# A change to a kernel

A Trainium2 kernel in raw Bass. Each change is traced through the code before it is run; then its result is given, and at the end why.

## The inputs

From the reference program:

~~~python
D_MODEL = 1024
BATCH = 1
SEQ = 512
DEPTH = 2
CHUNK = 64
Q_BLOCK = 128
D_MIX = D_MODEL
N_GROUPS = 4
GROUP_WIDTH = D_MIX // N_GROUPS
HEAD_DIM = 64
GROUP_HEADS = GROUP_WIDTH // HEAD_DIM
MLA_Q_LORA = D_MODEL // 4
MLA_KV_LORA = D_MODEL // 8
MLA_NOPE = HEAD_DIM
MLA_ROPE = HEAD_DIM // 2
MLA_V = HEAD_DIM
ROPE_BASE = 10000.0
DIFF_QK = HEAD_DIM // 2
IDX_HEADS = 8
IDX_DIM = 32
TOPK_MAX = 256
CONV_WIDTH = 3
NUM_BUCKETS = 32
MAX_DISTANCE = 128
N_BIAS_HEADS = 2 * GROUP_HEADS + GROUP_HEADS
NORM_EPS = 1e-6
NEG = -1e30
IN_COLS = sum(w for _, w in IN_SPLITS)
DEPTH_2 = 1
MIX_WIDTH = D_MODEL
N_HEADS = MIX_WIDTH // HEAD_DIM
N_HEADS_B = N_HEADS // 4
N_HEADS_A = N_HEADS - N_HEADS_B
WIDTH_A = N_HEADS_A * HEAD_DIM
WIDTH_B = N_HEADS_B * HEAD_DIM
DILATED_PATTERNS = ((128, 1), (512, 4), (2048, 16))
DIL_BLOCK = 128
MOBA_BLOCK = 256
MOBA_TOPK = 3
MOBA_QCHUNK = 64
N_MEM = 256
CROSS_HEADS = 4
CROSS_HEAD_DIM = D_MODEL // CROSS_HEADS
REL_BUCKETS = 32
def setup_inputs(seed=0):
    out = dict(first_inputs(seed))
    for name, value in second_inputs(seed + 1).items():
        if name != "x":
            out[name + "_2"] = value
    return out
def setup_inputs(seed=0):
    import zlib
    import numpy as np
    out = dict(_drawn_inputs(seed))
    spreads = {}
    factors = {'mla_qa_g': 8.0,
     'mla_kva_g': 7.48,
     'g_out_b_2': 3.321,
     'g_cross_2': 8.0,
     'g_mem_2': 8.0,
     'g_ffn2_2': 3.751}
    for name, (base, spread) in spreads.items():
        noise = np.random.default_rng([zlib.crc32(name.encode()), seed]).standard_normal(out[name].shape)
        drawn = base * np.exp(spread * noise) if base else spread * noise
        out[name] = __import__('jax').numpy.asarray(drawn.astype(out[name].dtype))
    for name, factor in factors.items():
        out[name] = (out[name] * factor).astype(out[name].dtype)
    return out
~~~

## The kernel

This version passes the check below. Parts that the changes do not touch are left out, as marked.

~~~python
from contextlib import ExitStack
import numpy as np
import concourse.bass as bass
from concourse import mybir
P = 128
S = 512
D = 1024
KC = D // P
NT = S // P
NQB = S // P
DEPTH = 2
CHUNK = 64
# ... lines 13 to 15 left out
MEM = 256
HD = 64
EPS = 1e-6
# ... lines 19 to 26 left out
P_NORM, P_QA, P_KVA, P_SUBLN, P_CONV, P_LINIT, P_LCOMP, P_LAM = 0, 8, 10, 11, 12, 18, 19, 20
N_PAR = P_LAM + 4 * 32
# ... lines 29 to 37 left out
ACT = mybir.ActivationFunctionType
BIAS_JOB, XT_JOB = 0, 4
PRE_JOBS = 12
# ... lines 41 to 61 stand in the diff
PREP = {}
# ... lines 63 to 69 stand in the diff
    ("Q1", "MT0", "K1", "MT1", "MT2", "VT1", "MT3", "VN1"),
    ("MSUM", "Q2", "K2", "VT2", "MROOT", "VN2"),
    ("Q3", "K3", "VT3", "KV0", "VN3", "KV1"),
# ... lines 73 to 80 left out
MIX_JOB = {name: FFN1_JOB + FFN_JOBS + n for n, name in enumerate(MIX_ORDER)}
MIX_TAKE = [name for name in MIX_ORDER if name[:2] not in ("VN", "MT", "MS", "MR")]
MIX_SLOT = {name: PAIR_AT + n for n, name in enumerate(MIX_TAKE)}
# ... lines 84 to 120 left out
LAYER_SM, LAYER_GR, LAYER_PAIRS = 64, 48, 6
LOOK = 3
SUM_CHUNK = 4
STEPS, B_STEPS, C_STEP = 32, 16, 24
FILL_STEPS = STEPS + 2
QB_ORDER = (0, 3, 1, 2)
def step_qb(s):
    return QB_ORDER[s // 2 % 4 if s < B_STEPS else s % 4]
# ... lines 129 to 132 left out
def attention_cost(s):
    blocks = 0.0
    if s < STEPS:
        blocks += (0.33 if s < B_STEPS or s >= C_STEP else 0.44) * (step_qb(s) + 1)
    if 2 <= s:
        blocks += (0.25 if s - 2 < B_STEPS else 0.46) * (step_qb(s - 2) + 1)
    return blocks
def fill_plan():
    pieces = []
    for name in FILLERS:
        if name in SLOT_OF:
            pieces += [(name, k, 0.68) for k in range(KC)]
        else:
            pieces.append((name, 0, {"UQ": 2.9, "UK": 1.5, "UV": 1.5, "VN": 0.5, "SS": 0.5, "SR": 1.0}[name[:2]]))
    level = (sum(p[2] for p in pieces) + sum(attention_cost(s) for s in range(FILL_STEPS))) / FILL_STEPS
    plan, s, spent = [[] for _ in range(FILL_STEPS)], 0, 0.0
    for name, k, cost in pieces:
        while s < FILL_STEPS - 1 and spent + cost / 2 > (s + 1) * level - sum(attention_cost(t) for t in range(s + 1)):
# ... lines 151 to 156 stand in the diff
ENDED = [[name for name in FILLERS if END[name] == s] for s in range(FILL_STEPS)]
O_STEP = (10, 18, 22, 26, 30, 34)
SQUARE_STEP = O_STEP[1] + 1
SUBLN_OUT = END["SR1"]
# ... lines 161 to 167 stand in the diff
          6: max(END["GT6"], END["DH0"]) + 3, 7: max(END["GT7"], END["DH1"]) + 3}
Y_ORDER = sorted(range(KC), key=lambda c: (Y_HIGH[c], c))
assert Y_ORDER.index(2) < Y_ORDER.index(3) < Y_ORDER.index(6) < Y_ORDER.index(7) and max(Y_HIGH.values()) < LAST_STEP
MIX_STEPS = 4 * KC
def mix_plan():
    plan = [[] for _ in range(MIX_STEPS)]
    for w, names in enumerate(MIX_WINDOWS):
        pieces = []
# ... lines 176 to 183 left out
        level, s, spent = (sum(p[2] for p in pieces) + sum(costs)) / 4, 0, 0.0
        for name, k, cost in pieces:
# ... lines 186 to 194 left out
R_NORM, R_LATENT, R_SUBLN, LAYER_ROOTS = 0, 1, 2, 3
# ... lines 196 to 201 left out
def width(qb):
    return (qb + 1) * P
# ... lines 204 to 210 left out
def build(nc, x, wstream, params, gains, tab1, tab2, hot1, hot2, rope, ident_in, mem, lines1, lines2, out):
    ctx = ExitStack()
    with ctx:
# ... lines 214 to 220 left out
        def sem(name):
            return ctx.enter_context(nc.semaphore(name))
# ... lines 223 to 226 left out
        turned = [bank("turned0"), bank("turned1")]
# ... lines 228 to 240 left out
        par = sb("par", [P, N_PAR])
# ... lines 242 to 244 left out
        ms = sb("ms", [P, 16])
        prob = sb("prob", [P, 4, S])
        sq = prob
        negmax = sb("negmax", [P, 4])
        rowsum = sb("rowsum", [P, 4])
        rrow = sb("rrow", [P, 4])
# ... lines 251 to 256 left out
        at = [0]
        def view(*shape):
            n = int(np.prod(shape))
            v = arena[:, at[0]:at[0] + n]
            at[0] += n
            assert at[0] <= ARENA
            if len(shape) == 1:
                return v
            return v.rearrange("p (a b) -> p a b", b=shape[1])
# ... lines 266 to 273 left out
        bqT, bkT, cqT, ckT = view(2, S), view(2, S), view(2, S), view(2, S)
        cqn, ckvn = cqT, ckT[:, 0, :]
        vA, vBC = view(NT, 4 * HD), view(NT, 8 * HD)
        dBC = view(4, S)
        dB, dC = dBC[:, 0:2, :], dBC[:, 2:4, :]
        dU = tmp
        index = view(NQB - 1, S)
        relu = dBC
        cbias = view(4, S)
# ... lines 283 to 288 stand in the diff
        at[0] = 0
        xnat = view(NT, D)
        linebuf, hotbuf, tabbuf = view(2, FW), view(2, FW), view(2, 16)
        at[0] = 0
        bias2 = view(N_B2 + 1, S)
        qT2, kT2, v2 = view(2, S), view(2, S), view(2, S)
        vT2 = tanh
        at2 = at[0]
        memnat, memT, memN = view(2, D), view(KC, MEM), view(KC, MEM)
# ... lines 298 to 300 left out
        at[0] = at2
# ... lines 302 to 315 left out
        job_free = [sem("job_free0"), sem("job_free1")]
        sq_ready, sq_added, sum_done = sem("sq_ready"), sem("sq_added"), sem("sum_done")
        mean_ready, root_ready = sem("mean_ready"), sem("root_ready")
        spread_ready, spread_done = sem("spread_ready"), sem("spread_done")
# ... lines 320 to 326 left out
        topk_step = sem("topk_step")
        mask_ready, cbias_ready = sem("mask_ready"), sem("cbias_ready")
        krope_moved, krope_step, kA_ready = sem("krope_moved"), sem("krope_step"), sem("kA_ready")
# ... lines 330 to 335 stand in the diff
        min_ready, exp_ready = sem("min_ready"), sem("exp_ready")
        rrow_ready, scaled_ready = sem("rrow_ready"), sem("scaled_ready")
        rrow_step = sem("rrow_step")
# ... lines 339 to 347 left out
        xg_ready, final_turned, out_saved = sem("xg_ready"), sem("final_turned"), sem("out_saved")
        onat_ready = [sem("onat_ready0"), sem("onat_ready1")]
        UNITS = layer_units()
# ... lines 351 to 356 stand in the diff
        def layer_job(L, name):
            return L * LAYER_JOBS + (PRE_JOBS + JOB[name])
        def bank_of(name):
            return (PRE_JOBS + JOB[name]) % 2
        def uses(L, name):
            return L * (LAYER_JOBS // 2) + (PRE_JOBS + JOB[name]) // 2
        def wait_out(eng, L, *names):
            for b in range(2):
                last = max((JOB[name] for name in names if bank_of(name) == b), default=None)
                if last is not None:
                    eng.wait_ge(job_free[b], uses(L, JOBS[last]) + 1)
        def wait_out2(eng, *jobs):
            for j in jobs:
                eng.wait_ge(job_free[j % 2], j // 2 + 1)
        def slot_used(eng, n):
            for at, j0, parts in ((FFN1_AT, FFN1_JOB, 0), (FFN2_AT, FFN2_JOB, 2 * KC)):
                if at <= n < at + 2 * FC:
                    eng.wait_ge(job_done, j0 + n - at + 1)
# ... lines 375 to 387 left out
        def _(sp):
# ... lines 389 to 401 left out
            sp.dma_start(ropes[HD:HD + 32, :, :], rope).then_inc(bias1_loaded, 16)
            def load(n, s):
                src = wstream[n] if isinstance(n, int) else wstream[bass.ds(n, 1)].rearrange("a p n -> p (a n)")
                sp.dma_start(ring[:, s, :], src).then_inc(wload[s], 16)
            with sp.Fori(0, DEPTH) as L:
                for i in range(LAYER_SLOTS):
                    sp.wait_ge(job_done, layer_job(L, JOBS[SLOT_JOB[i]]) + 1)
# ... lines 409 to 438 left out
        def _(pool):
# ... lines 440 to 443 left out
            pool.memset(halves[0:HD, 0:1], 1.0).then_inc(ones_set, 1)
            pool.memset(halves[HD:P, 1:2], 1.0).then_inc(ones_set, 1)
            def root(n):
                pool.tensor_tensor(ms[:, 0:n], ms[:, 0:n], mhalf[:, 0:n], ALU.pow).then_inc(root_ready, 1)
# ... lines 448 to 469 left out
            def layer(L):
                def prepare_after(name):
                    for i in PREP.get(name, ()):
                        if on_pool(i):
                            make_low(i % RING, i % 2, L * LAYER_SPLIT + (split_no(i) + 1))
                def after_low(i):
                    pool.wait_ge(pool_lo_ready, L * POOL_LOWS + (low_no(i) + 1))
                rows = slice(HD, HD + 32)
                prepare_after("KI")
                after_low(SLOT_OF["CQ0"])
                pool.wait_ge(krope_moved, L + 1)
                for n in range(2):
# ... lines 482 to 490 stand in the diff
                after_low(SLOT_OF["BK1"])
                pool.wait_ge(relu_ready, L * IDX_UNITS + IDX_UNITS)
                for h in range(4):
                    pool.tensor_tensor(kA[rows, h, :], krope[rows, 0, :], krope[rows, 1, :], ALU.add).then_inc(kA_ready, 1)
                pool.wait_ge(kA_ready, L * 4 + 4)
                def q_rope(h, low):
                    after_low(low)
                    wait_out(pool, L, f"UQ{h}")
# ... lines 499 to 501 left out
                    pool.tensor_tensor(qA[rows, h, :], qA[rows, h, :], swq[rows, h, :], ALU.add).then_inc(qA_ready, 1)
                    pool.wait_ge(qA_ready, L * 4 + (h + 1))
                def c_bias(a):
                    n = cbias_users.index(a)
                    branch, pair, qb, h, m = UNITS[a]
                    if n == 0:
                        pool.wait_ge(mask_ready, L * 3 + 3)
                        pool.wait_ge(job_done, layer_job(L, "SS1") + 1)
                    if n >= 4:
                        pool.wait_ge(min_ready, L * LAYER_SM + (cbias_users[n - 4] + 1))
                    pool.tensor_tensor(cbias[:, n % 4, 0:width(qb)], index[:, qb - 1, 0:width(qb)],
                                       rising(bias1[:, 8 + 2 * pair + h, :], width(qb)), ALU.add).then_inc(cbias_ready, 1)
                for s in range(FILL_STEPS):
                    for name in ENDED[s]:
                        prepare_after(name)
                        if name == "SS1":
                            wait_out(pool, L, "SS0", "SS1")
# ... lines 519 to 530 left out
            for c in range(1, KC - 1):
# ... lines 532 to 534 left out
                pool.tensor_tensor(sqg[0], sqg[0], sqg_of(c), ALU.add).then_inc(sqg_added, 1)
# ... lines 536 to 568 left out
        def _(pe):
# ... lines 570 to 631 left out
            with pe.Fori(0, DEPTH) as L:
                def bank_free(name):
                    pe.wait_ge(job_free[bank_of(name)], uses(L, name))
# ... lines 635 to 652 left out
                def in_job(name, there=None):
                    for k in range(KC):
                        in_chunk(name, k, there)
# ... lines 656 to 659 left out
                def turn_v(n):
                    b = proj[bank_of(f"VN{n}")]
                    bank_free(f"VN{n}")
                    wait_out(pe, L, f"VT{n}")
                    for t in range(NT):
                        mm = pe.transpose(b[:, t * P:(t + 1) * P], vstage[:, n % 2, t * P:(t + 1) * P], ident[:, :])
# ... lines 666 to 672 stand in the diff
                for t in range(NT):
                    mm = pe.matmul(proj[bank_of("WI")][:, 8 * t:8 * (t + 1)], wT[:, t * P:(t + 1) * P], ident[0:8, 0:8],
                                   start=True, stop=True)
                mm.then_inc(job_done, 1)
                def idx_pair(n):
# ... lines 678 to 681 left out
                    for p, (q, k) in enumerate(((idx_hi, idx_hi), (idx_hi, idx_lo), (idx_lo, idx_hi))):
                        for i in range(2):
                            h, qb = idx_unit(n + i)
                            r = 32 * (h % 4)
                            mm = pe.matmul(score[i][:, 0:width(qb)], rounded(q[r:r + 32, h // 4, qb * P:(qb + 1) * P]),
                                           rounded(k[r:r + 32, 2, 0:width(qb)]), start=(p == 0), stop=(p == 2))
                            if p == 2:
                                mm.then_inc(idx_done, 1)
                for n, name in enumerate(IDX_JOBS):
                    for k in range(KC):
# ... lines 692 to 698 stand in the diff
                mm.then_inc(latsum_done, 1)
                in_job("VT0")
# ... lines 701 to 716 stand in the diff
                def up_v(half):
                    w, b = raw_slot("UV"), proj[bank_of(f"UV{half}")]
                    bank_free(f"UV{half}")
                    for t in range(2):
                        tok = (2 * half + t) * P
                        mm = pe.matmul(b[:, t * 256:(t + 1) * 256], ckvn[:, tok:tok + P], w[:, 0:2 * P], start=True, stop=True)
# ... lines 723 to 752 left out
                def scores(s):
                    if s == 0:
                        pe.wait_ge(relu_ready, L * IDX_UNITS + IDX_UNITS)
                        wait_out(pe, L, "BQ0", "BK0")
                    else:
                        pe.wait_ge(min_ready, L * LAYER_SM + 2 * s)
                    if s == B_STEPS // 2:
                        wait_out(pe, L, "BQ1", "BK1")
                    if s == B_STEPS:
                        pe.wait_ge(qA_ready, L * 4 + 4)
                        pe.wait_ge(kA_ready, L * 4 + 4)
                        wait_out(pe, L, "UK0", "UK1")
                    if s == C_STEP:
                        wait_out(pe, L, "SQ0", "SK0")
                    if s == C_STEP + 4:
                        wait_out(pe, L, "SQ1", "SK1")
                    for b in range(2):
                        branch, pair, qb, h, m = UNITS[2 * s + b]
                        q, W = slice(qb * P, (qb + 1) * P), width(qb)
# ... lines 772 to 780 left out
                        pe.matmul(score[b][:, 0:W], lhsT, rhs, start=True, stop=True).then_inc(score_done, 1)
                def turn(s):
                    qb = step_qb(s)
                    if s == 0:
                        pe.wait_ge(latent_ready, L * 3 + 3)
                    pe.wait_ge(scaled_ready, L * LAYER_SM + (2 * s + 2))
# ... lines 787 to 793 left out
                def pv(s):
# ... lines 795 to 799 left out
                    if g % 8 == 1:
                        if o >= 2:
                            pe.wait_ge(o_free[o % 2], L * 3 + (o // 2))
                        if branch == "A":
                            wait_out(pe, L, "UV0", "UV1")
                        else:
                            wait_out(pe, L, f"VN{pair + 2 * (branch == 'C')}")
# ... lines 807 to 824 left out
                def out_chunks(c, chunks, wait=False):
                    name = f"OUT{c}"
                    i = SLOT_OF[name]
                    if chunks[0] == Y_ORDER[0]:
                        bank_free(name)
                        parts_ready(i)
                    mm = products(proj[bank_of(name)][:, :], i % RING, i % 2, chunks, yhi, ylo, chunk_of,
                                  first=(chunks[0] == Y_ORDER[0]), last=(chunks[-1] == Y_ORDER[-1]),
# ... lines 833 to 841 stand in the diff
            def bank2(j):
                pe.wait_ge(job_free[j % 2], j // 2)
                return proj[j % 2]
# ... lines 845 to 848 left out
            def h_there(norm):
                def there(k):
                    if k == SUM_CHUNK:
                        norm_sum(norm)
                        if norm == N_FIRST:
# ... lines 854 to 856 left out
                            add_squares(turned[0], NT, sqg_of(KC - 1)).then_inc(sumg_done, 1)
                    pe.wait_ge(h_ready, H_OF[norm] * KC + k + 1)
                return there
            def ffn(j0, n0, norm, r):
                s0 = low_no(n0)
                def up_jobs(i, first=False):
                    for s in range(4):
                        j = j0 + s
                        pe.wait_ge(job_free[j % 2], i * 2 + j // 2)
# ... lines 866 to 868 left out
                        if first and s == 0:
                            norm_spread(r)
                            if r == R_FIRST:
                                spread_roots(turned[0], spread[0][:, NT:2 * NT, :]).then_inc(R1_ready, 1)
# ... lines 873 to 876 left out
                with pe.Fori(0, 2) as i:
                    for c in range(4):
                        j = j1 + c
                        pe.wait_ge(job_free[j % 2], i * 2 + j // 2)
# ... lines 881 to 898 left out
            def kv_chunk(name, k):
                j, n, at = MIX_JOB[name], int(name[2:]), MIX_SLOT[name]
# ... lines 901 to 1060 left out
        def _(act):
# ... lines 1062 to 1065 left out
            act.dma_start(par[:, :], params[0]).then_inc(par_loaded, 16)
            for n, heads in enumerate((N_B1, N_B2)):
                for half in range(2):
                    j = BIAS_JOB + 2 * n + half
                    act.wait_ge(job_done, j + 1)
                    act.activation(linebuf[0:heads, n, half * (FW // 2):(half + 1) * (FW // 2)],
                                   proj[j % 2][0:heads, 0:FW // 2], ACT.Copy, scale=-1.0).then_inc(job_free[j % 2], 1)
# ... lines 1073 to 1076 left out
            def high(src, dst, ready, scale=1.0):
                act.activation(rounded(dst), src, ACT.Copy, scale=scale).then_inc(ready, 1)
# ... lines 1079 to 1095 left out
                    if c == SUM_CHUNK + 1:
                        second()
                    high(xT[:, c, :], hhi[:, c, :], hh_ready, gain_of(c))
# ... lines 1099 to 1108 stand in the diff
                    act.wait_ge(pv_done, pvs)
                act.activation(pT[:, g % 4, 0:W], turned[g % 2][:, 0:W], ACT.Copy).then_inc(turn_out, 1)
            act.wait_ge(wload[0], 16)
# ... lines 1112 to 1115 left out
            with act.Fori(0, DEPTH) as L:
                def take(name):
                    act.wait_ge(job_done, layer_job(L, name) + 1)
                    return proj[bank_of(name)]
                def prepare_after(name):
                    for i in PREP.get(name, ()):
                        act.wait_ge(wload[i % RING], L * (16 * LAYER_SLOTS // RING) + 16 * (i // RING + 1))
                        before = max(k for k in range(i) if k not in RAW and k % 2 == i % 2)
                        act.wait_ge(job_done, layer_job(L, JOBS[SLOT_JOB[before]]) + 1)
                        make_high(i % RING, i % 2)
# ... lines 1126 to 1129 left out
                act.wait_ge(job_done, layer_job(L, "QI0"))
                high_h(lambda c: par[:, P_NORM + c:P_NORM + c + 1], L,
                       lambda: act.wait_ge(job_free[bank_of("OUT7")], uses(L - 1, "OUT7") + 1), second_slot)
                copy_R(L * 2 + 1)
                for n, name in enumerate(("QI0", "QI1", "KI")):
                    prepare_after(name)
                    wait_out(act, L, name)
                    high(qidxT[:, n, :] if n < 2 else kidxT, idx_hi[:, n, :], idx_hi_ready)
# ... lines 1138 to 1147 stand in the diff
                    for n in range(per * i, per * (i + 1)):
                        qb = idx_unit(n)[1]
                        act.wait_ge(idx_done, L * IDX_UNITS + (n + 1))
# ... lines 1151 to 1158 stand in the diff
                def copy_v(n):
# ... lines 1160 to 1168 stand in the diff
                    act.activation(qA[0:96, h, :], src[0:96, :], ACT.Copy, scale=-(96 ** -0.5))
                    act.activation(swq[HD:HD + 32, h, :], src[96:P, :], ACT.Copy, scale=-(96 ** -0.5)).then_inc(job_free[bank_of(name)], 1)
                def copy_up_k(pair):
                    name = f"UK{pair}"
                    src = take(name)
                    act.activation(kA[0:HD, 2 * pair, :], src[0:HD, :], ACT.Copy)
                    act.activation(kA[0:HD, 2 * pair + 1, :], src[HD:P, :], ACT.Copy).then_inc(job_free[bank_of(name)], 1)
                def copy_up_v(half):
                    name = f"UV{half}"
                    src = take(name)
                    act.activation(vA[:, 2 * half:2 * half + 2, :], src[:, :].rearrange("p (t c) -> p t c", c=256), ACT.Copy)\
                        .then_inc(job_free[bank_of(name)], 1)
# ... lines 1181 to 1193 left out
                for s in range(LAST_STEP):
                    if 2 <= s < FILL_STEPS:
                        for g in step_groups(s - 2):
                            W = width(step_qb(s - 2))
                            act.wait_ge(turn_done, L * LAYER_GR + (g + 1))
                            if g >= 4:
                                act.wait_ge(pv_done, L * LAYER_GR + (g - 3))
# ... lines 1201 to 1207 stand in the diff
                                gate(int(name[2]))
                    if s == SQUARE_STEP:
                        for pair in range(2):
                            act.wait_ge(o_free[pair], L * 3 + 1)
                            act.activation(oBsq[:, pair, :], oB[:, pair, :], ACT.Square).then_inc(oBsq_ready, 1)
                    if s < FILL_STEPS:
# ... lines 1214 to 1228 left out
                act.dma_start(par[:, :], params[bass.ds(L + 1, 1)].rearrange("a p n -> p (a n)")).then_inc(par_loaded, 16)
# ... lines 1230 to 1251 left out
            def ffn(j0, n0, f, norm):
                def up_jobs(i):
                    for s in range(2):
                        j = j0 + 2 * s
                        prepare_up(i, 2 * s)
                        act.wait_ge(job_free[j % 2], i * 2 + (j // 2 + 1))
# ... lines 1258 to 1283 left out
            def kv_copy(n):
                j = MIX_JOB[f"KV{n}"]
                act.wait_ge(job_done, j + 1)
                if n < KC:
                    dst, src = ckT2[:, n, :], proj[j % 2][:, 0:MEM]
                else:
                    dst = cv2[:, :, (n - KC) * P:(n - KC + 1) * P]
                    src = proj[j % 2][:, 0:MEM].rearrange("p (t c) -> p t c", c=P)
# ... lines 1292 to 1380 left out
        def _(dve):
# ... lines 1382 to 1393 left out
            def mean_squares(src, parts):
                for to, src_at, n, size in parts:
                    ins = dve.tensor_scalar(ms[:, to:to + n], src[:, src_at:src_at + n], 1.0 / size, EPS, ALU.mult, ALU.add)
                return ins
            def spread_diag(r, to, columns):
                dve.wait_ge(root_ready, r + 1)
                for i, c in enumerate(columns):
                    ins = dve.tensor_scalar(to[:, i, :], ident[:, :], ms[:, c:c + 1], None, ALU.mult)
# ... lines 1402 to 1418 left out
            def row_rsum(n, i, times=None):
                dve.wait_ge(exp_ready, n)
                r = rrow[:, i:i + 1]
                if times is None:
                    dve.reciprocal(r, rowsum[:, i:i + 1]).then_inc(rrow_ready, 1)
                    return
                factor, count = times
                dve.reciprocal(r, rowsum[:, i:i + 1]).then_inc(rrow_step, 1)
                dve.wait_ge(rrow_step, count)
                dve.tensor_tensor(r, r, factor, ALU.mult).then_inc(rrow_ready, 1)
            def row_scale(n, i, W):
                dve.wait_ge(rrow_ready, n)
                dve.tensor_scalar(prob[:, i, 0:W], prob[:, i, 0:W], rrow[:, i:i + 1], None, ALU.mult).then_inc(scaled_ready, 1)
            def residual(j_done, j, c, scale):
                dve.wait_ge(job_done, j_done)
                dve.scalar_tensor_tensor(xT[:, c, :], proj[j % 2][:, :], scale, xT[:, c, :], ALU.mult, ALU.add)\
                    .then_inc(job_free[j % 2], 1)
# ... lines 1436 to 1439 left out
            for c in range(KC):
                j = XT_JOB + c
                dve.wait_ge(job_done, j + 1)
                dve.tensor_copy(xT[:, c, :], proj[j % 2][:, :]).then_inc(job_free[j % 2], 1)
# ... lines 1444 to 1447 left out
            with dve.Fori(0, DEPTH) as L:
                def prepare_after(name):
                    for i in PREP.get(name, ()):
                        if not on_pool(i):
                            make_low(i % RING, i % 2, L * LAYER_SPLIT + (split_no(i) + 1))
                def take(name):
                    dve.wait_ge(job_done, layer_job(L, name) + 1)
                    return proj[bank_of(name)]
                def out_of(name, dst, scale=1.0):
                    scaled(dst, take(name)[:, :], R[:, :], scale).then_inc(job_free[bank_of(name)], 1)
# ... lines 1458 to 1460 left out
                for i in range(2):
                    a = P_LAM + 64 * i
                    dve.tensor_tensor_reduce(lamtmp[:, 32 * i:32 * i + 32],
                                             par[:, a:a + 32], par[:, a + 32:a + 64], 1.0, 0.0,
                                             ALU.mult, ALU.add, lam[:, i:i + 1]).then_inc(lam_step, 1)
                dve.wait_ge(R_ready, L + 1)
                def low_idx(n):
                    src = qidxT[:, n, :] if n < 2 else kidxT
                    dve.wait_ge(idx_hi_ready, L * 3 + (n + 1))
                    dve.tensor_tensor(rounded(idx_lo[:, n, :]), src, idx_hi[:, n, :], ALU.subtract).then_inc(idx_lo_ready, 1)
                for n, name in enumerate(("QI0", "QI1", "KI")):
                    out_of(name, qidxT[:, n, :] if n < 2 else kidxT)
                    prepare_after(name)
                    if n:
                        low_idx(n - 1)
                low_idx(2)
                src = take("KR")
# ... lines 1478 to 1485 stand in the diff
                    for n in range(per * i, per * (i + 1)):
                        h, qb = idx_unit(n)
                        W = width(qb)
                        dve.wait_ge(relu_ready, L * IDX_UNITS + (n + 1))
                        w = widx[:, qb, h:h + 1]
                        if n < NQB - 1:
                            dve.tensor_scalar(index[:, qb - 1, 0:W], relu[:, n % 4, 0:W], w, None, ALU.mult).then_inc(idx_added, 1)
                        else:
# ... lines 1494 to 1507 stand in the diff
                dve.tensor_tensor(lam[:, 4:5], lam[:, 3:4], lam[:, 2:3], ALU.subtract).then_inc(lam_ready, 1)
                dve.tensor_tensor(lam[:, 6:7], par[:, P_SUBLN:P_SUBLN + 1], par[:, P_LCOMP:P_LCOMP + 1], ALU.mult).then_inc(lam_ready, 1)
                dve.wait_ge(lam_ready, L * 3 + 2)
                dve.tensor_tensor(lam[:, 5:6], lam[:, 4:5], par[:, P_LINIT:P_LINIT + 1], ALU.subtract).then_inc(lam_ready, 1)
# ... lines 1512 to 1523 stand in the diff
                    dve.memset(turnstile[:, 0:1], 0.0)
                    for qb in range(1, NQB):
                        row = index[:, qb - 1, 0:width(qb)]
                        if n % 2 == 0:
# ... lines 1528 to 1533 stand in the diff
                        dve.tensor_scalar(index[:, qb - 1, 0:width(qb)], index[:, qb - 1, 0:width(qb)], TAKEN / 2, NEG,
                                          ALU.is_gt, ALU.mult).then_inc(mask_ready, 1)
                def bias_of(a):
                    branch, pair, qb, h, m = UNITS[a]
                    if a in cbias_users:
                        return cbias[:, cbias_users.index(a) % 4, 0:width(qb)]
                    tile = {"A": N_B1, "B": 4 * pair + 2 * h + m, "C": 8 + 2 * pair + h}[branch]
                    return rising(bias1[:, tile, :], width(qb))
                def row_mins(s):
                    scores_there(L * LAYER_SM + (2 * s + 2), L * LAYER_GR + groups_before(s - 1) if s >= 2 else None)
# ... lines 1544 to 1546 left out
                    for b in range(2):
                        row_min((2 * s + b) % 4, width(step_qb(s)), score[b], bias_of(2 * s + b))
                def row_scales(s):
                    i, W = 2 * s % 4, width(step_qb(s))
# ... lines 1551 to 1564 stand in the diff
                    for b in range(2):
                        dve.tensor_scalar(prob[:, i + b, 0:W], prob[:, i + b, 0:W], rrow[:, i + b:i + b + 1], None, ALU.mult)\
                            .then_inc(scaled_ready, 1)
# ... lines 1568 to 1586 left out
                def conv(i, part):
# ... lines 1588 to 1593 left out
                    if part == 1:
                        dve.wait_ge(conv_step, s0 + 1)
                        dve.tensor_scalar(dC[:, i, :], dU[:, i, :], w[2], None, ALU.mult).then_inc(conv_step, 1)
                        for late in (1, 2):
                            dve.wait_ge(conv_step, s0 + (1 + late))
                            dve.scalar_tensor_tensor(dC[:, i, late:S], dU[:, i, 0:S - late], w[2 - late], dC[:, i, late:S],
                                                     ALU.mult, ALU.add).then_inc(conv_step, 1)
# ... lines 1601 to 1608 stand in the diff
                            ins = spread_diag(L * LAYER_ROOTS + R_SUBLN, spread[pair][:, NT * h:NT * (h + 1), :],
                                              [8 * pair + 2 * t + h for t in range(NT)])
                    ins.then_inc(spread_ready, 1)
                def subln_out(pair):
                    name = f"SR{pair}"
                    dve.scalar_tensor_tensor(oB[:, pair, :], oB[:, pair, :], lam[:, 6:7], take(name)[:, :],
                                             ALU.mult, ALU.mult).then_inc(job_free[bank_of(name)], 1)
# ... lines 1616 to 1664 left out
            def ffn(j0, n0, f, next_norm):
# ... lines 1666 to 1691 left out
                def low_inner(c, s):
                    dve.wait_ge(inner_split, c + (f * FC + 1))
                    at = (lambda t: t[:, c, :]) if isinstance(c, int) else \
# ... lines 1695 to 1750 left out
            def row_scales2(s):
                i, W = 2 * s % 4, width(QB_ORDER[s % 4])
# ... lines 1753 to 1758 left out
            def row_mins2(s):
                pair, W = s // 4, width(QB_ORDER[s % 4])
# ... lines 1761 to 1843 left out
def _layer_slots(w_in, w_uq, w_ukv, w_out):
# ... lines 1845 to 1847 left out
    p, at = {}, 0
# ... lines 1849 to 1881 left out
def kernel(**inputs):
# ... lines 1883 to 1928 left out
    aps = [nc.dram_tensor(k, v.shape, F32, kind="ExternalInput").ap() for k, v in arrays.items()]
    aps += [nc.dram_tensor(k, (n, FW), F32, kind="Internal").ap() for k, n in (("lines1", N_B1), ("lines2", N_B2))]
    aps.append(nc.dram_tensor("out", (S, D), F32, kind="ExternalOutput").ap())
# ... lines 1932 to 1934 left out
~~~

## The check

Each version is built for the chip and then run in the instruction-level simulator with its race detector on. The run must end, and the outputs must be finite and agree with the reference within bounds. A version can fail by a data race, a semaphore race, a deadlock, NaN or inf, wrong values, a read of memory that it has not written, or a refusal by the build. The simulator fills memory that was never written with NaN and refuses most reads of bytes that still belong to an earlier tile.

## Change 1, to the kernel above

~~~diff
--- before.py
+++ after.py
@@ -41,21 +41,22 @@
 STREAM = ("QI0", "QI1", "KI", "KR", "CQ0", "CQ1", "CKV", "BQ0", "BQ1", "BK0", "BK1", "SQ0", "SQ1", "SK0", "SK1",
           "VT0", "VT1", "VT2", "VT3", "GT0", "GT1", "GT2", "GT3", "UQ", "UK", "UV", "GT4", "GT5", "GT6", "GT7",
           "DB0", "DB1", "DC0", "DC1", "DH0", "DH1") + tuple(f"OUT{c}" for c in range(KC))
-TAKE = ("QI0", "QI1", "KI", "KR", "CQ0", "CQ1", "CKV", "BQ0", "BK0", "VT0", "BQ1", "BK1", "VT1", "UQ", "UK", "UV",
+TAKE = ("QI0", "QI1", "KI", "KR", "CQ0", "CQ1", "CKV", "BQ0", "BK0", "VT0", "BQ1", "BK1", "VT1", "UK", "UV", "UQ",
         "GT0", "GT1", "GT2", "GT3", "DB0", "VT2", "DB1", "VT3", "SQ0", "SK0", "SQ1", "SK1", "DC0", "DC1",
         "GT4", "GT5", "DH0", "DH1", "GT6", "GT7") + tuple(f"OUT{c}" for c in range(KC))
-FILLERS = ("BQ1", "BK1", "VT1", "UQ0", "VN1", "UQ1", "UQ2", "UQ3", "UK0", "UK1", "UV0", "UV1", "GT0", "GT1", "GT2", "GT3",
+FILLERS = ("BQ1", "VN0", "BK1", "VT1", "UK0", "UQ0", "UK1", "UQ1", "UV0", "UQ2", "UV1", "UQ3", "GT0", "VN1", "GT1", "GT2", "GT3",
            "DB0", "VT2", "DB1", "VN2", "VT3", "SQ0", "VN3", "SK0", "SQ1", "SK1", "SS0", "SS1", "DC0", "DC1", "SR0", "SR1",
            "GT4", "GT5", "DH0", "DH1", "GT6", "GT7")
-JOBS = ("QI0", "QI1", "KI", "KR", "WI", "CQ0", "CQ1", "CKV", "BQ0", "BK0", "VT0", "VN0") + FILLERS \
+JOBS = ("QI0", "QI1", "KI", "KR", "CQ0", "WI", "CQ1", "CKV", "BQ0", "BK0", "VT0") + FILLERS \
     + tuple(f"OUT{c}" for c in range(KC))
 JOB = {name: n for n, name in enumerate(JOBS)}
 J_OUT, LAYER_JOBS = JOB["OUT0"], len(JOBS)
-IDX_JOBS = ("CQ0", "CQ1", "CKV", "BQ0")
+LATENTS = ("CQ0", "CQ1", "CKV")
+IDX_JOBS = ("CQ1", "CKV", "BQ0", "BK0")
 TAKE_FROM = [STREAM.index(name) for name in TAKE]
 SLOT_OF = {name: i for i, name in enumerate(TAKE)}
 SLOT_JOB = [JOB[{"UQ": "UQ3", "UK": "UK1", "UV": "UV1"}.get(name, name)] for name in TAKE]
-RAW = tuple(SLOT_OF[name] for name in ("UQ", "UK", "UV"))
+RAW = tuple(SLOT_OF[name] for name in ("UK", "UV", "UQ"))
 LAYER_SPLIT = LAYER_SLOTS - len(RAW)
 LAYER_POOL = [i for i in range(4, SLOT_OF["OUT0"]) if i not in RAW]
 POOL_LOWS = len(LAYER_POOL)
@@ -63,7 +64,7 @@
 for _i in range(2, LAYER_SLOTS + 2):
     if _i not in RAW and _i - 2 not in RAW:
         PREP.setdefault(JOBS[SLOT_JOB[_i - 2]], []).append(_i)
-PREP["UQ1"], PREP["UV0"] = [RAW[2] + 1], [RAW[2] + 2]
+PREP["UK1"], PREP["UQ2"] = [RAW[2] + 1], [RAW[2] + 2]
 FFN_JOBS = 2 * FC + KC
 FFN1_JOB = PRE_JOBS + DEPTH * LAYER_JOBS
 MIX_WINDOWS = (
@@ -151,6 +152,8 @@
             s += 1
         plan[s].append((name, k))
         spent += cost
+        if name[:2] in ("VN", "SS1", "SR1"):
+            spent = max(spent, (s + 1) * level - sum(attention_cost(t) for t in range(s + 1)) + 0.01)
     return plan
 PLAN = fill_plan()
 END = {name: s for s, fills in enumerate(PLAN) for name, k in fills}
@@ -161,7 +164,9 @@
 assert END["SS0"] > SQUARE_STEP and END["SR0"] > END["SS1"] + 1
 MASK_STEP = 22
 TOPK_HALVES = 2 * TOPK // 8
-TOPK_AT = [[n for n in range(TOPK_HALVES) if n * MASK_STEP // TOPK_HALVES == s] for s in range(MASK_STEP)]
+TOPK_EARLY = 4
+TOPK_AT = [[TOPK_EARLY + n for n in range(TOPK_HALVES - TOPK_EARLY) if n * MASK_STEP // (TOPK_HALVES - TOPK_EARLY) == s]
+           for s in range(MASK_STEP)]
 ROPE_STEP = END["UQ3"] + 1
 LAST_STEP = FILL_STEPS + 4
 Y_HIGH = {0: C_STEP, 1: O_STEP[3] + 1, 2: SUBLN_OUT + 1, 3: SUBLN_OUT + 1, 4: O_STEP[4] + 1, 5: O_STEP[5],
@@ -283,6 +288,7 @@
         swq = cbias
         m8, turnstile = view(3, 8), view(2)
         lam, lamtmp = view(8), view(64)
+        bsum, beps = view(16), view(16)
         oB = krope
         oBsq = cbias[:, 0:2, :]
         wT = pT[0:8, 1, :]
@@ -330,6 +336,7 @@
         latsq_ready, latsum_done, latent_ready = sem("latsq_ready"), sem("latsum_done"), sem("latent_ready")
         rope_step, qA_ready = sem("rope_step"), sem("qA_ready")
         tanh_ready, gate_ready = sem("tanh_ready"), sem("gate_ready")
+        beps_ready = sem("beps_ready")
         lam_step, lam_exp, lam_ready = sem("lam_step"), sem("lam_exp"), sem("lam_ready")
         conv_step = sem("conv_step")
         score_done = sem("score_done")
@@ -351,6 +358,9 @@
         cbias_users = [a for a, u in enumerate(UNITS) if u[0] == "C" and u[2]]
         def sqg_of(c):
             return sqg[0 if c == 0 else 4 if c == KC - 1 else 1 + (c - 1) % 3]
+        def first_sum(s):
+            n = 8 * (s // 8) + 2 * step_qb(s) + s % 2
+            return bsum[:, n:n + 1]
         SPREAD_NO = {r: 2 * DEPTH + n for n, r in enumerate((R_FIRST, R_MIX, R_HEADS, R_CROSS, R_FFN2))}
         spread = [tmp[:, :, :].rearrange("p a b -> p (a b)").rearrange("p (a b) -> p a b", b=P),
                   tanh[:, :, :].rearrange("p a b -> p (a b)").rearrange("p (a b) -> p a b", b=P)]
@@ -482,9 +492,9 @@
                     pool.tensor_tensor(krope[rows, n, :], krope[rows, n, :], ropes[rows, n, :], ALU.mult).then_inc(krope_step, 1)
                 pool.wait_ge(krope_step, L * 2 + 2)
                 prepare_after("KR")
+                prepare_after("CQ0")
                 for name in IDX_JOBS:
                     prepare_after(name)
-                prepare_after("BK0")
                 pool.wait_ge(mean_ready, L * 2 + 2)
                 root(2 * NT)
                 prepare_after("VT0")
@@ -666,7 +676,7 @@
                     mm.then_inc(job_done, 1)
                 in_job("QI0", h_there)
                 norm_spread(L * LAYER_ROOTS + R_NORM)
-                for name in ("QI1", "KI", "KR"):
+                for name in ("QI1", "KI", "KR", "CQ0"):
                     in_job(name)
                 bank_free("WI")
                 wait_out(pe, L, "KR")
@@ -692,7 +702,6 @@
                         in_chunk(name, k)
                         if k in IDX_CHUNKS:
                             idx_pair(2 * (len(IDX_CHUNKS) * n + IDX_CHUNKS.index(k)))
-                in_job("BK0")
                 for c in range(3):
                     pe.wait_ge(latsq_ready, L * 3 + (c + 1))
                     mm = add_squares(turned[0], NT * (c // 2), sq[:, c, :], c == 0)
@@ -701,16 +710,15 @@
                 pe.wait_ge(spread_ready, L * LAYER_ROOTS + (R_LATENT + 1))
                 spread_roots(turned[1], spread[0][:, 0:NT, :])
                 spread_roots(turned[0], spread[0][:, NT:2 * NT, :]).then_inc(spread_done, 1)
-                turn_v(0)
                 def up_q(h):
-                    if h == 0:
-                        pe.wait_ge(latent_ready, L * 3 + 3)
                     w, b = raw_slot("UQ"), proj[bank_of(f"UQ{h}")]
                     bank_free(f"UQ{h}")
                     for k in range(2):
                         mm = pe.matmul(b[:, :], w[:, (2 * h + k) * P:(2 * h + k + 1) * P], cqn[:, k, :], start=(k == 0), stop=(k == 1))
                     mm.then_inc(job_done, 1)
                 def up_k(pair):
+                    if pair == 0:
+                        pe.wait_ge(latent_ready, L * 3 + 3)
                     w, b = raw_slot("UK"), proj[bank_of(f"UK{pair}")]
                     bank_free(f"UK{pair}")
                     pe.matmul(b[:, :], w[:, pair * P:(pair + 1) * P], ckvn, start=True, stop=True).then_inc(job_done, 1)
@@ -833,9 +841,9 @@
                                   there=(lambda k: pe.wait_ge(y_ready, L * KC + (Y_ORDER.index(k) + 1))) if wait else None)
                     if chunks[-1] == Y_ORDER[-1]:
                         mm.then_inc(job_done, 1)
-                out_chunks(0, Y_ORDER[:KC - 2], True)
+                out_chunks(0, Y_ORDER[:4], True)
                 out_chunks(1, Y_ORDER[:4])
-                out_chunks(0, Y_ORDER[KC - 2:], True)
+                out_chunks(0, Y_ORDER[4:], True)
                 out_chunks(1, Y_ORDER[4:])
                 for c in range(2, KC):
                     out_chunks(c, Y_ORDER)
@@ -1099,10 +1107,10 @@
             def copy_R(spreads):
                 act.wait_ge(spread_done, spreads)
                 act.activation(R[:, :], turned[1][:, :], ACT.Copy).then_inc(R_ready, 1)
-            def softmax_exp(n, i, W):
+            def softmax_exp(n, i, W, total=None):
                 act.wait_ge(min_ready, n)
                 act.activation(prob[:, i, 0:W], prob[:, i, 0:W], ACT.Exp, bias=negmax[:, i:i + 1], scale=-1.0,
-                               accum_out=rowsum[:, i:i + 1]).then_inc(exp_ready, 1)
+                               accum_out=rowsum[:, i:i + 1] if total is None else total).then_inc(exp_ready, 1)
             def copy_turned(g, W, turns, pvs):
                 act.wait_ge(turn_done, turns)
                 if pvs is not None:
@@ -1138,10 +1146,11 @@
                 wait_out(act, L, "KR")
                 act.activation(krope[HD:HD + 32, 1, :], krope[HD + 32:P, 1, :], ACT.Copy).then_inc(krope_moved, 1)
                 prepare_after("KR")
+                prepare_after("CQ0")
                 act.activation(widx[:, :, :].rearrange("p t h -> p (t h)"), take("WI")[:, 0:8 * NT], ACT.Copy)\
                     .then_inc(job_free[bank_of("WI")], 1)
                 def square_latent(n):
-                    wait_out(act, L, IDX_JOBS[n])
+                    wait_out(act, L, LATENTS[n])
                     act.activation(sq[:, n, :], cqn[:, n, :] if n < 2 else ckvn, ACT.Square).then_inc(latsq_ready, 1)
                 for i, name in enumerate(IDX_JOBS):
                     per = 2 * len(IDX_CHUNKS)
@@ -1151,8 +1160,8 @@
                         if n >= 4:
                             act.wait_ge(idx_added, L * IDX_UNITS + (n - 3))
                         act.activation(relu[:, n % 4, 0:width(qb)], score[n % 2][:, 0:width(qb)], ACT.Relu).then_inc(relu_ready, 1)
-                        if n == per * i + 1 and i > 0:
-                            square_latent(i - 1)
+                        if n == per * i + 1 and i < 3:
+                            square_latent(i)
                     prepare_after(name)
                 act.wait_ge(lam_step, L * 2 + 2)
                 act.activation(lam[:, 2:4], lam[:, 0:2], ACT.Exp).then_inc(lam_exp, 1)
@@ -1160,9 +1169,7 @@
                     src = take(f"VN{n}")
                     act.activation(vBC[:, :, n * P:(n + 1) * P], src[:, :].rearrange("p (t c) -> p t c", c=P), ACT.Copy)\
                         .then_inc(job_free[bank_of(f"VN{n}")], 1)
-                prepare_after("BK0")
                 prepare_after("VT0")
-                copy_v(0)
                 def copy_up_q(h):
                     name = f"UQ{h}"
                     src = take(name)
@@ -1201,7 +1208,8 @@
                             act.activation(pT[:, g % 4, 0:W], turned[g % 2][:, 0:W], ACT.Copy).then_inc(turn_out, 1)
                     if s < STEPS:
                         for a in (2 * s, 2 * s + 1):
-                            softmax_exp(L * LAYER_SM + (a + 1), a % 4, width(step_qb(s)))
+                            softmax_exp(L * LAYER_SM + (a + 1), a % 4, width(step_qb(s)),
+                                        first_sum(s) if s < B_STEPS and a == 2 * s else None)
                     if 1 <= s <= FILL_STEPS:
                         for name in ENDED[s - 1]:
                             if name[:2] == "GT":
@@ -1478,8 +1486,9 @@
                 scaled(wT, src[0:8, :], R[0:8, :], 1.0 / 16)
                 scaled(krope[HD:HD + 32, 0, :], src[HD:HD + 32, :], R[HD:HD + 32, :])
                 scaled(krope[HD + 32:P, 1, :], src[HD + 32:P, :], R[HD + 32:P, :]).then_inc(job_free[bank_of("KR")], 1)
-                latents = {"CQ0": cqn[:, 0, :], "CQ1": cqn[:, 1, :], "CKV": ckvn}
                 b_scale = -(32 ** -0.5)
+                early = {"CQ1": (cqn[:, 1, :], 1.0), "CKV": (ckvn, 1.0), "BQ0": (bqT[:, 0, :], b_scale), "BK0": (bkT[:, 0, :], 1.0)}
+                out_of("CQ0", cqn[:, 0, :])
                 wait_out(dve, L, "WI")
                 for i, name in enumerate(IDX_JOBS):
                     per = 2 * len(IDX_CHUNKS)
@@ -1494,14 +1503,10 @@
                             dve.wait_ge(idx_added, L * IDX_UNITS + (n - 2))
                             dve.scalar_tensor_tensor(index[:, qb - 1, 0:W], relu[:, n % 4, 0:W], w, index[:, qb - 1, 0:W],
                                                      ALU.mult, ALU.add).then_inc(idx_added, 1)
-                    if name == "BQ0":
-                        out_of(name, bqT[:, 0, :], b_scale)
-                    else:
-                        out_of(name, latents[name])
+                    out_of(name, *early[name])
                 dve.wait_ge(idx_added, L * IDX_UNITS + IDX_UNITS)
                 for qb in range(1, NQB):
                     dve.memset(index[0:CHUNK, qb - 1, width(qb) - CHUNK:width(qb)], -NEG).then_inc(topk_step, 1)
-                out_of("BK0", bkT[:, 0, :])
                 dve.wait_ge(latsum_done, L + 1)
                 mean_squares(turned[0], ((0, 0, NT, 256), (NT, NT, NT, 128))).then_inc(mean_ready, 1)
                 dve.wait_ge(lam_exp, L + 1)
@@ -1512,12 +1517,6 @@
                 spread_diag(L * LAYER_ROOTS + R_LATENT, spread[0], range(2 * NT)).then_inc(spread_ready, 1)
                 def stage_v(n):
                     out_of(f"VT{n}", vstage[:, n % 2, :])
-                stage_v(0)
-                dve.wait_ge(spread_done, L * 2 + 2)
-                for c in range(3):
-                    t = cqn[:, c, :] if c < 2 else ckvn
-                    dve.scalar_tensor_tensor(t, t, par[:, P_QA + c:P_QA + c + 1], turned[1 - c // 2][:, :], ALU.mult, ALU.mult)\
-                        .then_inc(latent_ready, 1)
                 steps = 3 * (1 + TOPK_HALVES)
                 def topk_half(n):
                     dve.wait_ge(topk_step, L * steps + (3 * n + 3))
@@ -1528,6 +1527,14 @@
                             dve.max(m8[:, qb - 1, :], row).then_inc(topk_step, 1)
                         else:
                             dve.match_replace(row, m8[:, qb - 1, :], row, TAKEN).then_inc(topk_step, 1)
+                for n in range(TOPK_EARLY):
+                    topk_half(n)
+                stage_v(0)
+                dve.wait_ge(spread_done, L * 2 + 2)
+                for c in range(3):
+                    t = cqn[:, c, :] if c < 2 else ckvn
+                    dve.scalar_tensor_tensor(t, t, par[:, P_QA + c:P_QA + c + 1], turned[1 - c // 2][:, :], ALU.mult, ALU.mult)\
+                        .then_inc(latent_ready, 1)
                 def mask():
                     for qb in range(1, NQB):
                         dve.wait_ge(topk_step, L * steps + (steps - 3 + qb))
@@ -1551,14 +1558,13 @@
                     r = rrow[:, i:i + 2]
                     dve.wait_ge(exp_ready, L * LAYER_SM + (2 * s + 2))
                     if s < B_STEPS:
-                        dve.reciprocal(r, rowsum[:, i:i + 2]).then_inc(rrow_step, 1)
+                        r = rrow[:, i + 1:i + 2]
+                        dve.reciprocal(r, rowsum[:, i + 1:i + 2]).then_inc(rrow_step, 1)
                         dve.wait_ge(rrow_step, L * B_STEPS + (s + 1))
-                        dve.tensor_tensor(rrow[:, i + 1:i + 2], rrow[:, i + 1:i + 2], lam[:, 5:6], ALU.mult).then_inc(rrow_ready, 2)
-                        dve.tensor_scalar(prob[:, i, 0:W], prob[:, i, 0:W], rrow[:, i:i + 1], None, ALU.mult).then_inc(scaled_ready, 1)
+                        dve.scalar_tensor_tensor(r, r, lam[:, 5:6], first_sum(s), ALU.mult, ALU.mult).then_inc(rrow_ready, 2)
                         dve.wait_ge(rrow_ready, L * LAYER_SM + (2 * s + 2))
-                        dve.wait_ge(scaled_ready, L * LAYER_SM + (2 * s + 1))
-                        dve.scalar_tensor_tensor(prob[:, i, 0:W], prob[:, i + 1, 0:W], rrow[:, i + 1:i + 2], prob[:, i, 0:W],
-                                                 ALU.mult, ALU.add).then_inc(scaled_ready, 1)
+                        dve.scalar_tensor_tensor(prob[:, i, 0:W], prob[:, i + 1, 0:W], r, prob[:, i, 0:W],
+                                                 ALU.mult, ALU.add).then_inc(scaled_ready, 2)
                         return
                     dve.reciprocal(r, rowsum[:, i:i + 2]).then_inc(rrow_ready, 2)
                     dve.wait_ge(rrow_ready, L * LAYER_SM + (2 * s + 2))
@@ -1601,8 +1607,12 @@
                         dve.wait_ge(conv_step, s0 + 4)
                         dve.tensor_tensor(dC[:, i, :], dC[:, i, :], dB[:, i, :], ALU.mult).then_inc(conv_step, 1)
                 def subln_mean(pair):
-                    ins = mean_squares(take(f"SS{pair}"), ((8 * pair, 0, 2 * NT, HD),))
-                    ins.then_inc(job_free[bank_of(f"SS{pair}")], 1)
+                    if pair == 0:
+                        dve.scalar_tensor_tensor(beps, bsum, EPS, bsum, ALU.mult, ALU.mult).then_inc(beps_ready, 1)
+                    src, at = take(f"SS{pair}"), slice(8 * pair, 8 * pair + 8)
+                    dve.wait_ge(beps_ready, L + 1)
+                    dve.scalar_tensor_tensor(ms[:, at], src[:, 0:2 * NT], 1.0 / HD, beps[:, at], ALU.mult, ALU.add)\
+                        .then_inc(job_free[bank_of(f"SS{pair}")], 1)
                 def subln_diag():
                     for pair in range(2):
                         for h in range(2):
~~~

### Trace

1. The diff in order:
 - TAKE, FILLERS, JOBS, IDX_JOBS, RAW, PREP: job, slot and bank order; VN0 becomes a filler, CQ0 moves before WI, BK0 joins the index loop.
 - fill_plan: `spent` is raised after VN.
 - TOPK_EARLY = 4; TOPK_AT covers the rest.
 - `bsum`, `beps` (16 columns each), `beps_ready`, `first_sum`.
 - pool, PE, ACT and DVE follow the new order; the latent_ready wait moves from up_q to up_k.
 - OUT0/OUT1 chunk split 4+4.
 - `softmax_exp` gets `total`; row_scales for B and subln_mean are rewritten.

2. Job numbers. New JOBS: QI0 0, QI1 1, KI 2, KR 3, CQ0 4, WI 5, CQ1 6, CKV 7, BQ0 8, BK0 9, VT0 10, BQ1 11, VN0 12, BK1 13, VT1 14, UK0 15, UQ0 16, UK1 17, UQ1 18, UV0 19, UQ2 20, UV1 21, UQ3 22, GT0 23, VN1 24. VN0 only moved from the head list to FILLERS, so LAYER_JOBS is unchanged and bank parity holds across layers. PE issues KR, CQ0, WI, then CQ1, CKV, BQ0, BK0, the latent sums, VT0, then the fillers: that is JOBS order, so `job_done` counts match.

3. Does a bank wait close a cycle at the start? CQ0 (bank 0) needs KI freed, by DVE. WI (bank 1) needs KR freed, by DVE before `out_of("CQ0", ...)`. CQ1 needs CQ0 freed; DVE does that before `wait_out(dve, L, "WI")`. CKV needs WI freed; ACT takes WI after `prepare_after("CQ0")`, which needs slot 2's ring space and job CQ0, both earlier. No cycle.

4. Index loop. ACT at i = 0, n = 1 squares LATENTS[0] = CQ0, whose release DVE issued before the loop. At i = 1 it waits for CQ1, which DVE frees after the units of i = 0; their relus are already issued by ACT. At i = 2 CKV, likewise. `sq` has its three rows, latsq_ready gets 3, and PE reads them after BK0. In `early` DVE writes bkT row 0 from BK0, and scores(0) waits for BQ0 and BK0. The removed `latents` name has no printed reader.

5. Slots. TAKE: CQ0 4, CQ1 5, CKV 6, BQ0 7, BK0 8, VT0 9, BQ1 10, BK1 11, VT1 12, UK 13, UV 14, UQ 15, GT0 16. PREP yields KR:[5], CQ0:[6], CQ1:[7], CKV:[8], BQ0:[9], BK0:[10], VT0:[11], BQ1:[12], UK1:[16], UQ2:[17], GT0:[18]. Pool and ACT call these in rising slot order. RING is left out; the earlier placement (slot 17 after UQ3's slot was freed) fits four. Then slot 17 loads after slot 13 is done with UK1, job 17, and is prepared after UQ2, job 20. Slot 16 loads after VT1 and is prepared after UK1. SLOT_JOB stays monotone (17, 21, 22, 23), so the loader does not block on a later job. The low slot passed to q_rope stands in left-out lines.

6. The plan. Slot fillers number 23: 23*8*0.68 = 125.12, the rest 22.6, attention 57.0, so level = 204.72/34 = 6.0212. Step 0 allows 5.6912. BQ1's eight pieces give 5.44; VN0 tests 5.44 + 0.25 = 5.69, just inside, so it lands in step 0, or in step 1 at worst. Either is before pv's first VN0 wait, which falls at pv of step 0 or 1, issued two steps later by the planning function. UK1 lands in step 4, UQ2 in 5, UQ3 in 6, GT0 in 7, so ROPE_STEP is 7, well before step 16.

7. Do the asserts hold? SS0 is tested near 101.4; step 21 allows 98.1 and step 22 allows 102.75, so it is 22 or a little later, above SQUARE_STEP = 19. Two DC jobs (10.88) separate SS1 from SR0, giving SR0 at about 25, above SS1 + 1. The two-letter `name[:2]` never equals "SS1" or "SR1", so those entries are inert. Y_HIGH peaks at no more than 33 + 3 = 36, under LAST_STEP 38.

8. The moved VN0. PE's turn_v(0) waits for VT0's release and for bank 0. DVE runs `stage_v(0)` before its step loop, so the wait is met. VT2 reuses vstage slot 0 after `take("VT2")`, a job later than VN0; VT3 likewise after VN1. The generic ACT call of copy_v for fillers is in left-out lines; VN1 to VN3 already took that route.

9. The latent wait. UK0 is the first reader of ckvn and comes before UQ0; it waits `latent_ready >= L*3+3`. UQ and UV follow on the same PE queue. turn(0) keeps its own wait before overwriting `turned`.

10. Top-k. Three memsets raise topk_step by 3; topk_half(0) waits for L*steps + 3. Early halves are 0 to 3; TOPK_AT gives 4 + n for n in 0..27, with 27*22//28 = 21, so half 31 is reached in step 21. Each half adds 3, and the mask waits unchanged totals. The function is now defined before its first call.

11. B softmax. first_sum gives column 8*(s//8) + 2*qb + s%2; s = 0 → 0, s = 2 (qb 3) → 6, s = 15 (qb 2) → 13. subln_diag reads `8 * pair + 2 * t + h`, the same layout, and the 16 steps fill all 16 columns. DVE waits exp_ready 2s+2 before reading bsum and rowsum column i+1. Column i of rowsum is no longer written for B; does anything still read it? The reciprocal is now only i+1, and A and C write theirs.

12. Algebra: p0 + p1*(lam5*sum0/sum1) is sum0 times the former combination. subln uses mean square + EPS*sum0², so its root carries 1/sum0 and cancels exactly. Finite: sums lie in about 1 to 512.

13. Counts and ordering: rrow_ready +2 and scaled_ready +2 per B step equal the former totals. The reciprocal is followed by the rrow_step wait before the in-place product, which is followed by the rrow_ready wait before the combine. The Trainium skill warns that program order on the Vector engine does not make a read-after-write safe, and both dependencies have semaphores. The removed scaled_ready wait went with the instruction it guarded.

14. beps: computed once a layer at pair 0, then `wait_ge(beps_ready, L + 1)`. SS0 falls after step 19, so all B exponentials were awaited. In the next layer ACT rewrites bsum only after min_ready from DVE, which issues it after its own waits on beps_ready and rrow_ready. One PSUM input and one SBUF input are legal for the Vector engine. The new views add 128 bytes per partition; ARENA is not printed.

15. OUT: chunks 0–3 of OUT0, then of OUT1 whose y parts were already awaited, then 4–7 of each. Separate banks, first and last flags by Y_ORDER ends: each group opens and closes once.

16. No fault found. The riskiest access is bsum's read across engines; `dve.wait_ge(exp_ready, L * LAYER_SM + (2 * s + 2))` closes it. Residual risk lies in left-out lines: arena size, RING, q_rope's low slot. The forecast is a pass.

Verdict before the run: it passes the check (chance of passing: 82 in 100).

### Result

The version deadlocked.

~~~text
DeadlockException: Deadlock detected!
simulate(): machine quiescent with 15 timeline(s) still parked — deadlock:
  Core 0: PL waits for PE, PE waits for ACT, ACT waits for DVE, DVE waits for PL.
  The program has branches, so an instruction said to be still to come may never run.
  Core 0: PL is stuck at I-1016 (TensorTensor, kernel.py:522
~~~

## Trying a fix

The message has Pool (PL) stuck at kernel.py:522, the `cbias` tensor_tensor of `c_bias`, waiting for PE; the rest is cut. Its only printed wait on PE is at n == 0: `job_done` of SS1. Unit 50 (step 25, qb 3) is the first needing `cbias`, so `row_mins(25)` on DVE and then ACT's exponential stop, and PE cannot get past their results. Step 7 missed that the new `spent = max(...)` never gives its surplus back: VN1, VN2 and VN3 add 2.66, 3.32 and 4.34. SS0 is tested at 111.77, not 101.4; step 24 allows 110.38, so SS0 and SS1 fall in step 25. PE likely meets a wait there that DVE serves only after `row_mins(25)`. The repair must end the step after a VN without inflating `spent`; SS1 then returns to step 22. The "SS1" and "SR1" entries never match two letters and go.

~~~diff
--- before.py
+++ after.py
@@ -153,6 +153,6 @@
         plan[s].append((name, k))
         spent += cost
-        if name[:2] in ("VN", "SS1", "SR1"):
-            spent = max(spent, (s + 1) * level - sum(attention_cost(t) for t in range(s + 1)) + 0.01)
+        if name[:2] == "VN":
+            s += 1
     return plan
 PLAN = fill_plan()
~~~

Pieces after a VN still start in the next step, but `spent` holds real cost. VN0 to VN3 land in steps 0, 8, 15 and 18; SS0 is tested at 101.45 and SS1 at 101.95, both under step 22's 102.75 and above SQUARE_STEP 19. SR0 falls in step 25, SR1 in 26, and Y_HIGH stays at most 36, so the asserts hold. The remaining risk is a fault after step 25, in the second layer, or in values the deadlock hid. Chance of passing: 83 in 100.

The patched version passed the check.

The pass confirms that leaving surplus room out of `spent` removes the deadlock while a VN still ends its step. This cures the schedule fault and adds no wait; the patched version was not run on a chip. It gives up the jumps' delay: VN2 and VN3 move from steps 16 and 20 to 15 and 18. That PE meets a wait served after `row_mins(25)` guessed at left-out lines. Two figures before the run were rounded wrongly: VN3's jump is 4.33, not 4.34, and SS0 is tested at 111.76, not 111.77; the steps do not change. An assertion that `END["SS1"]` comes before step 25, the first with a `cbias` user, is still missing.

## Why change 1 failed

The deciding rule is the code's own semaphore cycle. The wait on SS1 is needed because `oBsq = cbias[:, 0:2, :]` is still read by the SS jobs, so weakening it would not be a repair. Before the change nothing raised `spent`, and SS1 fell in step 22, ahead of the first cbias user. A chip would hang too: the Trainium skill's page on debugging hangs counts unsatisfiable semaphore waits among the usual causes.

The trace in hindsight. Step 7 went wrong: "SS0 is tested near 101.4; step 21 allows 98.1 and step 22 allows 102.75". That sum leaves out the line step 1 had noted, where `spent` is raised after VN. Carried through, it also puts SR0 in 28, not "about 25".

Step 7 then compared SS1 only with the printed assertions, none of which holds SS1 to a step ahead of the first `cbias` user. No step visited `c_bias`, whose printed wait on job SS1 together with the alias of `oBsq` sets that deadline; step 13's counts and step 14's SS0 timing did not touch it.

A smaller slip: GT0 ends in step 8, not 7 as step 6 has it. VN0 is in step 0, the first of the two places step 6 allows. In the patched version step 7's estimates hold: SS0 is in step 22 and SR0 in 25.

To carry over. When a change to a static schedule planner adds a jump to its running cost, replay the plan with the jump included and compare each job's new step with every wait on that job by another engine, here `c_bias` on SS1, and not only with the assertions in the file.
